# A change to a kernel

A Trainium2 kernel in raw Bass. Each change is traced through the code before it is run; then its result is given, and at the end why.

## The inputs

From the reference program:

~~~python
D_MODEL = 2048
BATCH = 1
SEQ = 512
DEPTH = 1
CHUNK = 64
D_MIX = D_MODEL
SB_HEADS = 8
SB_HEAD_DIM = 128
D_SB = SB_HEADS * SB_HEAD_DIM
POOL_WINDOWS = (2, 4, 8, 16)
POOL_GROUPS = len(POOL_WINDOWS)
D_POOL = D_MIX - D_SB
POOL_GROUP = D_POOL // POOL_GROUPS
D_IN = 4 * D_SB + 2 * D_POOL
Q_BLOCK = 128
EPS = 1e-6
kernel_name = "hybrid_stickbreak_pool_block"
_drawn_inputs = setup_inputs
def setup_inputs(seed: int = 0) -> dict:
    key = jax.random.key(seed)
    ks = jax.random.split(key, 8)
    x = jax.random.normal(ks[0], (BATCH, SEQ, D_MODEL), jnp.float32)
    pre_norm_gain = 1.0 + 0.05 * jax.random.normal(ks[1], (DEPTH, D_MODEL), jnp.float32)
    w_in = jax.random.normal(ks[2], (DEPTH, D_MODEL, D_IN), jnp.float32) * D_MODEL ** -0.5
    w_pool = jax.random.normal(ks[3], (DEPTH, POOL_GROUPS, POOL_GROUP, POOL_GROUP), jnp.float32) * POOL_GROUP ** -0.5
    pool_scale = 1.0 + 0.1 * jax.random.normal(ks[4], (DEPTH, D_POOL), jnp.float32)
    w_out = jax.random.normal(ks[5], (DEPTH, D_MIX, D_MODEL), jnp.float32) * D_MIX ** -0.5
    post_norm_gain = 1.0 + 0.05 * jax.random.normal(ks[6], (DEPTH, D_MODEL), jnp.float32)
    return {"x": x, "pre_norm_gain": pre_norm_gain, "w_in": w_in, "w_pool": w_pool,
            "pool_scale": pool_scale, "w_out": w_out, "post_norm_gain": post_norm_gain}
def setup_inputs(seed=0):
    import zlib
    import numpy as np
    out = dict(_drawn_inputs(seed))
    spreads = {}
    factors = {}
    for name, (base, spread) in spreads.items():
        noise = np.random.default_rng([zlib.crc32(name.encode()), seed]).standard_normal(out[name].shape)
        drawn = base * np.exp(spread * noise) if base else spread * noise
        out[name] = __import__('jax').numpy.asarray(drawn.astype(out[name].dtype))
    for name, factor in factors.items():
        out[name] = (out[name] * factor).astype(out[name].dtype)
    return out
~~~

## The kernel

This version passes the check below. Parts that the changes do not touch are left out, as marked.

~~~python
from contextlib import ExitStack
import concourse.bass as bass
from concourse import mybir
F32 = mybir.dt.float32
F32R = mybir.dt.float32r
ACT = mybir.ActivationFunctionType
ALU = mybir.AluOpType
AX_X = mybir.AxisListType.X
P = 128
BANK = 512
SEQ = 512
D = 2048
KT = D // P
HEADS = 8
# ... lines 15 to 19 left out
TT = SEQ // P
CHUNK = 2048
KC = CHUNK // BANK
KK = KT // KC
# ... lines 24 to 34 left out
HALF = SEQ // 2
KH = KT // 2
OPERAND = KH * SEQ
QUARTER = KH * P
UNITS = HEAD_CHUNKS // 2
UNIT_KINDS = PER_HEAD
LAST_UNIT = UNITS - 1
# ... lines 42 to 45 left out
RAW_SLOTS = 7
# ... lines 47 to 49 left out
ROLE = [[3, 2, 0, 5, 4, 6, 1]]
# ... lines 51 to 53 left out
OUT_KK = (0, 2, 3, 1)
MIX_ORDER = (0, 1, 2, 3, 8, 9, 10, 11, 12, 13, 4, 5, 6, 14, 15, 7)
# ... lines 56 to 76 stand in the diff
    return ROLE[LAST_UNIT][j % RAW_SLOTS]
def late_slot(t):
    r = t % LATE_SLOTS
    return half_slot(r + 1) if r < RAW_SLOTS else r
def slot_turns():
    landed = [0] * LATE_SLOTS
    turn = {}
    def lands(key, slot):
# ... lines 85 to 97 left out
def hybrid_layer(nc, xT, x, pre_gain, w_v, w_heads, w_pool, pool_scale, w_out, post_gain, out):
    with ExitStack() as ctx:
        def sb(name, shape, dt=F32, scope=ctx):
            return scope.enter_context(nc.sbuf_tensor(name, shape, dt))
        def sem(name):
            return ctx.enter_context(nc.semaphore(name))
# ... lines 104 to 109 left out
        mix = sb("mix", [P, KT * SEQ])
# ... lines 111 to 125 left out
        ones_col = sb("ones_col", [P, 1])
        pre_gain_col = sb("pre_gain_col", [P, KT])
# ... lines 128 to 134 stand in the diff
        neg_not_first = sb("neg_not_first", [P, 1])
        half, row_root = ms_col[:, 0:1], ss_col[:, 0:1]
# ... lines 137 to 146 left out
        with ExitStack() as outs:
            post_gain_rows = sb("post_gain_rows", [P, D], scope=outs)
# ... lines 149 to 174 left out
            work = sb("work", [P, SEQ], scope=heads)
# ... lines 176 to 193 left out
        ps = ctx.enter_context(nc.psum_tensor("ps", [P, 8 * BANK], F32))
        def bank(i):
            return ps[:, i * BANK:(i + 1) * BANK]
        scores = ps[:, 0:TRI_COLS]
        Y = 3
        ACC = 4
        POOL = 6
# ... lines 201 to 208 stand in the diff
        gain_loaded = sem("gain_loaded")
        scale_loaded = sem("scale_loaded")
# ... lines 211 to 213 left out
        raw_loaded = [sem(f"raw_loaded{i}") for i in range(LATE_SLOTS)]
# ... lines 215 to 267 left out
        y_free = sem("y_free")
# ... lines 269 to 286 left out
        o_chunk_done = sem("o_chunk_done")
        rows_done = sem("rows_done")
        rows_free = sem("rows_free")
        rows_squared = sem("rows_squared")
# ... lines 291 to 294 left out
        s_summed = sem("s_summed")
        s_hi_done = sem("s_hi_done")
        s_split = sem("s_split")
        s3_hi_done = sem("s3_hi_done")
        s3_split = sem("s3_split")
        late_hi_done = sem("late_hi_done")
# ... lines 301 to 308 stand in the diff
        half_set = sem("half_set")
        root_ready = sem("root_ready")
# ... lines 311 to 319 left out
        FINAL = [(i * D // FINAL_PIECES, (i + 1) * D // FINAL_PIECES) for i in range(FINAL_PIECES)]
        LAST_ROW = TAIL_ROWS[-1]
        beside = ps[:, (ACC + 2) * BANK:(ACC + 2) * BANK + 1]
        last_tile = ps[:, (ACC + 1) * BANK:(ACC + 2) * BANK + 1]
        def rows_part(s, a, b):
# ... lines 325 to 336 stand in the diff
                return raw_slot(raw_lo if lo else raw, slot)
# ... lines 338 to 353 stand in the diff
            return a_ops[:, a:a + 2 * SEQ].rearrange(
                "p (k t) -> p k t", k=2)[:, :, lo * HALF:(lo + 1) * HALF]
        def s3_operand(lo, q):
            a = 4 * q * SEQ
            return a_ops[:, a:a + 4 * SEQ].rearrange(
                "p (k t) -> p k t", k=2)[:, :, lo * SEQ + HALF:(lo + 1) * SEQ]
        def mix_pair(q, half, tok):
            k = half * KH + 2 * q
# ... lines 362 to 371 left out
        def late_hi(t):
            if t < LAST:
                return hi_slot(t)
            a = OP_AT[1] * OPERAND + (t - LAST) * QUARTER
            return a_ops[:, a:a + QUARTER]
# ... lines 377 to 385 left out
        def mix_part(k, lo):
            a = (2 * k + lo) * SEQ
            return a_ops[:, a:a + SEQ]
# ... lines 389 to 412 left out
        def _(sp):
# ... lines 414 to 450 left out
            def load_b(u, p):
# ... lines 452 to 454 left out
                slot = ROLE[u][p]
# ... lines 456 to 459 left out
            for p, last in ((1, 9), (0, 10), (4, 11), (3, 12), (5, 13)):
                sp.wait_ge(step_done, last + 1)
                load_b(0, p)
            for u in range(LAST_UNIT):
                i, r = u // UNIT_KINDS, u % UNIT_KINDS
                if r == 3:
                    sp.wait_ge(y_done, 2 * i + 1)
                    load_wp(2 * i)
                for freed, p in enumerate(LOAD_ORDER):
                    sp.wait_ge(step_done, step_of(u, freed) + 1)
                    if r == 3 and freed == 3:
                        sp.wait_ge(pool_done, 2 * i + 1)
                        load_wp(2 * i + 1)
                    load_b(u + 1, p)
            def load_half(j):
                slot = half_slot(j)
                a = j % 2 * QUARTER
                sp.dma_start(raw_slot(raw, slot),
# ... lines 478 to 489 stand in the diff
            sp.wait_ge(o_split, 1)
            load_half(RAW_SLOTS)
            for t in range(RAW_SLOTS - 1):
                sp.wait_ge(o_split, t + 2)
                load_late(t)
            sp.wait_ge(o_split, OUT_HALVES)
            load_late(RAW_SLOTS - 1)
            sp.wait_ge(o_chunk_done, KK)
            sp.dma_start(post_gain_rows[:, :],
# ... lines 499 to 501 left out
            sp.wait_ge(s_split, 3 * PAIRS)
            load_late(RAW_SLOTS + 2)
            for t in range(LATE_SLOTS, LATE_STEPS + 4):
# ... lines 505 to 511 stand in the diff
            for s in ROW_ORDER:
                for a, b in FINAL:
                    stored += 1
                    sp.wait_ge(final_done, stored)
                    sp.dma_start(out[s][:, a:b], rows_part(s, a, b)).then_inc(out_stored, 16)
            sp.wait_ge(out_stored, 16 * stored)
        @block.scalar
        def _(act):
            act.dma_start(pre_gain_col[:, :], pre_gain).then_inc(gain_loaded, 16)
            act.preload_act_table_set("natural_log_exp_and_others")
            def x_hi_of(i):
# ... lines 523 to 526 left out
                act.activation(x_hi[i % X_SLOTS][:, :], mix_tile(k), ACT.Copy,
                               scale=pre_gain_col[:, k:k + 1]).then_inc(x_hi_done, 1)
            def w_hi_of(g):
                u, p = (g - V_STEPS) // PRODUCTS, (g - V_STEPS) % PRODUCTS
                slot = step_slot(g)
# ... lines 532 to 843 left out
            def s_hi_of(q, op):
                act.wait_ge(o_chunk_done, op)
                if op == 3:
                    act.wait_ge(s_summed, 3 * PAIRS + 2 * q + 2)
                    src = sum_pair(o_sum[q % 2])
                else:
                    act.wait_ge(s_summed, 3 * q + op)
# ... lines 851 to 867 stand in the diff
                    act.wait_ge(step_done, STEPS)
                    if t == HI_SLOTS - 1:
                        act.wait_ge(s_split, 3 * PAIRS)
# ... lines 871 to 919 stand in the diff
                s_hi_of(q, 2)
# ... lines 921 to 924 left out
            for t in range(LAST - 2):
                late_hi_of(t + 2)
                if t + 2 >= LAST - PAIRS:
                    late_hi_of(t + 2 + PAIRS)
# ... lines 929 to 950 stand in the diff
            dve.memset(ones_col[:, :], 1.0).then_inc(vec_const, 1)
# ... lines 952 to 958 left out
            def x_lo_of(i):
                k = V_ORDER[i]
                dve.wait_ge(x_hi_done, i + 1)
                dve.scalar_tensor_tensor(x_lo[i % X_SLOTS][:, :], mix_tile(k), pre_gain_col[:, k:k + 1],
                                         x_hi[i % X_SLOTS][:, :].bitcast(F32),
                                         ALU.mult, ALU.subtract).then_inc(x_split, 1)
            def w_lo_of(g):
                dve.wait_ge(w_hi_done, g + 1)
                slot = step_slot(g)
# ... lines 968 to 1347 left out
            def s_sums(q):
# ... lines 1349 to 1359 left out
                dve.scalar_tensor_tensor(sum_pair(o_sum[1]), sum_pair(o_sum[0]), -1.0, a11,
                                         ALU.mult, ALU.subtract).then_inc(s_summed, 1)
                dve.tensor_tensor(a21, a11, a21, ALU.subtract).then_inc(s_summed, 1)
            def s4_sums(q):
                t = sum_pair(o_sum[q % 2])
                dve.wait_ge(s_split, 2 * PAIRS + max(q - 1, 0))
                dve.tensor_tensor(t, mix_pair(q, 1, 1), mix_pair(q, 1, 0), ALU.subtract).then_inc(s_summed, 1)
                dve.wait_ge(s_summed, 3 * PAIRS + 2 * q + 1)
                dve.tensor_tensor(t, t, mix_pair(q, 0, 1), ALU.add).then_inc(s_summed, 1)
            def s_lo_of(q, op):
                dve.wait_ge(s_hi_done, 2 * PAIRS + q + 1 if op == 3 else 2 * q + op)
                src = o_sum[q % 2] if op == 3 else o_sum[op - 1]
                dve.tensor_tensor(s_operand(1, op, q), sum_pair(src), s_operand(0, op, q).bitcast(F32),
                                  ALU.subtract).then_inc(s_split, 1)
            def s3_lo_of(q):
                dve.wait_ge(s3_hi_done, q + 1)
                dve.tensor_tensor(s3_operand(1, q), mix_pair(q, 0, 1), s3_operand(0, q).bitcast(F32),
                                  ALU.subtract).then_inc(s3_split, 1)
            def late_lo_of(t):
# ... lines 1379 to 1433 stand in the diff
                                  ALU.add).then_inc(out_ms_ready, 1)
# ... lines 1435 to 1442 left out
                    late_lo_of(q)
# ... lines 1444 to 1454 stand in the diff
                if t == 0:
# ... lines 1456 to 1484 stand in the diff
                    if s in TAIL_ROWS:
                        dve.wait_ge(tail_loaded[s], 16)
                        residual = tail_rows(s, a, b)
                    else:
                        t = LATE_STEPS + 2 * n + a // QUARTER
                        dve.wait_ge(raw_loaded[late_slot(t)], TURN["late", t])
                        residual = late_raw(t)[:, a % QUARTER:a % QUARTER + b - a]
                    rows = rows_part(s, a, b)
                    dve.scalar_tensor_tensor(rows, rows, out_rstd[:, s:s + 1], residual,
# ... lines 1494 to 1519 stand in the diff
            pool.iota(positions[:, :], [[1, MAX_WINDOW]], base=1, channel_multiplier=0,
# ... lines 1521 to 1535 left out
            def add_b(u, p, done):
                slot = ROLE[u][p]
# ... lines 1538 to 1541 left out
                pool.dma_start(raw_slot(raw, slot), w_heads[unit_chunks(u)[1]][:, a:a + QUARTER],
                               accum_op=ALU.add).then_inc(done, 16)
            add_b(0, 1, t1_summed)
            add_b(0, 4, t3_summed)
            for u in range(UNITS):
# ... lines 1547 to 1557 left out
                if u < LAST_UNIT:
# ... lines 1559 to 1573 stand in the diff
                                   ALU.pow).then_inc(out_rstd_ready, 1)
            row_rstd(0, ROW_ORDER[0])
            row_rstd(1, ROW_ORDER[1])
            pool.wait_ge(out_summed, 6)
            pool.wait_ge(half_set, 1)
# ... lines 1579 to 1585 stand in the diff
        def _(pe):
            def three(dst, sta, mov, first, last):
                pe.matmul(dst, sta[0], mov[0], start=first, stop=False, skip_group_check=True)
                pe.matmul(dst, sta[0], mov[1], start=False, stop=False, skip_group_check=True)
                return pe.matmul(dst, sta[1], mov[0], start=False, stop=last, skip_group_check=True)
            def both(pair, a, b):
                return pair[0][:, a:b], pair[1][:, a:b]
            def values_step(i):
                slot = i % RAW_SLOTS
                hi, lo = hi_slot(i), raw_slot(raw_lo, slot)
                xh, xl = x_hi[i % X_SLOTS], x_lo[i % X_SLOTS]
                if i == 0:
# ... lines 1598 to 1605 left out
                    for g in range(2):
                        pe.wait_ge(*((w0_split, 1) if g == 0 else (w_split, 1)))
                        for s in range(TT):
                            cols = slice(g * BANK, (g + 1) * BANK)
# ... lines 1610 to 1729 left out
            def pool_tiles(z):
# ... lines 1731 to 1734 left out
                for t in range(2):
                    mm = three(bank(POOL + t), both((wp_hi, wp_lo), t * P, (t + 1) * P),
                               both((mixed_hi, mixed_lo), 0, SEQ), z % 2 == 0, z % 2 == 1)
                mm.then_inc(pool_done, 1)
            for u in range(UNITS):
                i, r = u // UNIT_KINDS, u % UNIT_KINDS
                h0, h1 = 2 * i, 2 * i + 1
                for p in range(PRODUCTS):
# ... lines 1743 to 1757 left out
                    if r == 4:
                        if p == 1:
# ... lines 1760 to 1771 stand in the diff
            def mix_needed(c):
                pe.wait_ge(mix_split, (4, 8, 15, 16)[c])
# ... lines 1774 to 1818 stand in the diff
                    return a_ops[:, a:a + P], a_ops[:, a + HALF:a + HALF + P]
                k = tile + (KH if p in (5, 6) else 0)
# ... lines 1821 to 1857 stand in the diff
                    if i == 0:
                        pe.wait_ge(late_split, SPLIT_AT[t] + 1)
                    mm = form_tile(t, i)
                mm.then_inc(c11_done, 1)
def kernel(x, pre_norm_gain, w_in, w_pool, pool_scale, w_out, post_norm_gain):
# ... lines 1863 to 1865 left out
    x, w_in, w_out = np.asarray(x)[0], np.asarray(w_in)[0], np.asarray(w_out)[0]
# ... lines 1867 to 1893 left out
~~~

## The check

Each version is built for the chip and then run in the instruction-level simulator with its race detector on. The run must end, and the outputs must be finite and agree with the reference within bounds. A version can fail by a data race, a semaphore race, a deadlock, NaN or inf, wrong values, a read of memory that it has not written, or a refusal by the build. The simulator fills memory that was never written with NaN and refuses most reads of bytes that still belong to an earlier tile.

## Change 1, to the kernel above

~~~diff
--- before.py
+++ after.py
@@ -56,21 +56,28 @@
 OUT_HALVES = 2 * KK
 OUT_SLOTS = 4
 PAIRS = KH // 2
-LATE = [("plain", q) for q in range(2 * PAIRS)]
-LATE += [(p, q) for q in range(PAIRS) for p in (0, 1, 2, 6)]
-LATE += [(4, 0), (4, 1), (3, 0), (4, 2), (4, 3)] + [(3, q) for q in range(1, PAIRS)]
-LATE += [(5, q) for q in range(PAIRS)]
+PARTS = {"A": PAIRS // 2, "B": PAIRS}
+LATE = [("A", 0, 0), ("A", 0, 1)]
+LATE += [("A", p, q) for q in range(PARTS["A"]) for p in (1, 2, 6)]
+LATE += [("A", p, q) for p in (4, 5, 3) for q in range(PARTS["A"])]
+LATE += [("B", p, q) for q in range(PAIRS) for p in (0, 1, 2, 6)]
+LATE += [("B", p, q) for p, q in ((4, 0), (4, 1), (3, 0), (4, 2), (4, 3), (3, 1), (3, 2), (3, 3))]
+LATE += [("B", 5, q) for q in range(PAIRS)]
 LATE_STEPS = len(LATE)
 LATE_SLOTS = 10
 LATE_OF = {kind: t for t, kind in enumerate(LATE)}
-LAST = LATE_OF[5, 0]
+LAST = LATE_OF["B", 5, 0]
 SPLIT_ORDER = list(range(LAST - PAIRS)) + [t for q in range(PAIRS) for t in (LAST - PAIRS + q, LAST + q)]
 SPLIT_AT = {t: n for n, t in enumerate(SPLIT_ORDER)}
-FORM = 2 * PAIRS
 ROW_ORDER = (2, 3, 0, 1)
 TAIL_ROWS = (0, 1)
 QUADRANT = 32
 QUADRANTS = P // QUADRANT
+COLUMNS = ((0, BANK), (BANK, BANK + HALF), (BANK + HALF, 2 * BANK), (2 * BANK, 3 * BANK), (3 * BANK, D))
+BLOCKS = len(COLUMNS)
+A0, A1, B0, B1 = range(1, BLOCKS)
+def late_end(g, p):
+    return LATE_OF[g, p, PARTS[g] - 1]
 def step_of(u, p):
     return V_STEPS + PRODUCTS * u + p
 def half_slot(j):
@@ -128,7 +135,7 @@
         pool_scale_col = sb("pool_scale_col", [P, 2 * GROUPS])
         count_fix = sb("count_fix", [P, GROUPS * MAX_WINDOW])
         positions = sb("positions", [P, MAX_WINDOW])
-        out_ss = sb("out_ss", [P, TT * 4])
+        out_ss = sb("out_ss", [P, TT * BLOCKS])
         out_ms = sb("out_ms", [P, TT])
         out_rstd = sb("out_rstd", [P, TT])
         not_first = sb("not_first", [P, 1])
@@ -201,8 +208,15 @@
         V_BANK = ((ACC, ACC + 1, 2, 0), (1, Y, POOL, POOL + 1))
         def product_bank(g):
             return bank(ACC + g % 2)
-        def rows_bank(dc, s):
-            return bank((ACC if dc % 2 == 0 else 0) + s)
+        def rows_bank(s):
+            return bank(ACC + s)
+        A_BANK = {0: 0, 2: 0, 5: 0, 1: 1, 3: 1, 6: 2, 4: 3}
+        def a_bank(p):
+            return bank(A_BANK[p])
+        def a_tile(p, i):
+            return a_bank(p)[:, i * HALF:(i + 1) * HALF]
+        def by_token_tile(t):
+            return t.rearrange("p (i c) -> p i c", i=2)
         FORM_BANK = {0: ACC, 5: ACC, 1: ACC + 2, 3: ACC + 2, 2: 0, 4: 0, 6: 2}
         def form_bank(p, i):
             return bank(FORM_BANK[p] + i)
@@ -301,8 +315,10 @@
         late_split = sem("late_split")
         late_done = sem("late_done")
         late_summed = sem("late_summed")
-        late_t1 = [sem(f"late_t1_{q}") for q in range(PAIRS)]
-        late_t3 = [sem(f"late_t3_{q}") for q in range(PAIRS)]
+        late_t1 = {(g, q): sem(f"late_t1_{g}{q}") for g in PARTS for q in range(PARTS[g])}
+        late_t3 = {(g, q): sem(f"late_t3_{g}{q}") for g in PARTS for q in range(PARTS[g])}
+        a_kept = sem("a_kept")
+        a_joined = sem("a_joined")
         kept = sem("kept")
         joined = sem("joined")
         c11_done = sem("c11_done")
@@ -325,12 +341,20 @@
             at = (KH + 2 * s) * SEQ + a if a < D // 2 else 2 * s * SEQ + a - D // 2
             return mix[:, at:at + b - a]
         def rows_tile_of(s, dc):
-            return rows_part(s, dc * BANK, (dc + 1) * BANK)
+            return rows_part(s, *COLUMNS[dc])
+        def a_rows(i, dc):
+            at = (KH + 4 * i) * SEQ
+            a, b = COLUMNS[dc]
+            return by_token_tile(mix[:, at:at + 4 * SEQ])[:, :, a:b]
         def ss_at(s, dc):
-            return 4 * s + (0, 1, 3, 2)[dc]
-        FORM_TILES = ((2, 2), (2, 3), (3, 2), (3, 3), (0, 3), (1, 3), (0, 2), (1, 2))
+            return BLOCKS * s + (0, 1, 2, 4, 3)[dc]
+        ROW_TILES = [(s, 0) for s in range(TT)]
+        ROW_TILES += [(2, A0), (3, A0), (2, A1), (3, A1), (0, A0), (1, A0), (0, A1), (1, A1)]
+        ROW_TILES += [(2, B0), (2, B1), (3, B0), (3, B1), (0, B1), (1, B1), (0, B0), (1, B0)]
+        A_SECOND, A_FIRST = ROW_TILES[4:8], ROW_TILES[8:12]
+        B_SECOND = ROW_TILES[12:16]
         def rows_count(s, dc):
-            return TT * dc + s + 1 if dc < 2 else 2 * TT + FORM_TILES.index((s, dc)) + 1
+            return ROW_TILES.index((s, dc)) + 1
         def late_raw(t, lo=False):
             slot = late_slot(t)
             if slot < RAW_SLOTS:
@@ -338,16 +362,23 @@
             if slot < RAW_SLOTS + 2:
                 return raw_slot(raw_more_lo if lo else raw_more, slot - RAW_SLOTS)
             return (raw_last_lo if lo else raw_last)[:, :]
-        def out_weights_of(dc, q):
+        def late_weights_of(g, col, half, q):
+            if g == "A":
+                chunk = w_out[KK + half * PARTS["A"] + q].rearrange("p (k c) -> p k c", k=KC)
+                return chunk[:, :, col * HALF:(col + 1) * HALF]
+            q += half * PAIRS
             a = q % 2 * QUARTER
-            return w_out[KK * dc + q // 2][:, a:a + QUARTER]
+            return w_out[KK * (2 + col) + q // 2][:, a:a + QUARTER]
+        def late_place(t):
+            raw_t = late_raw(t)
+            return raw_t.rearrange("p (k c) -> p k c", k=KC) if LATE[t][0] == "A" else raw_t
         def tail_rows(s, a, b):
             return x_rows[:, s * D + a:s * D + b]
         def late_base(t):
-            kind, q = LATE[t]
-            if kind == "plain":
-                return out_weights_of(1, q)
-            return out_weights_of(2 if kind in (0, 1, 5, 6) else 3, q if kind in (0, 1, 4) else PAIRS + q)
+            g, p, q = LATE[t]
+            return late_weights_of(g, int(p in (2, 3, 4)), int(p not in (0, 1, 4)), q)
+        SUMS = {("A", q): 2 * q + 1 for q in range(PARTS["A"])}
+        SUMS.update({("B", q): 2 * (PARTS["A"] + q) + 1 for q in range(PAIRS)})
         OP_AT = {1: 4, 2: 5, 3: 6}
         def s_operand(lo, op, q):
             a = OP_AT[op] * OPERAND + 2 * q * SEQ
@@ -478,12 +509,12 @@
                              w_out[OUT_KK[j // 2]][:, a:a + QUARTER]).then_inc(raw_loaded[slot], 16)
             def load_late(t):
                 if t < LATE_STEPS:
-                    src = late_base(t)
+                    dst, src = late_place(t), late_base(t)
                 else:
                     n = t - LATE_STEPS
                     a = n % 2 * QUARTER
-                    src = x[ROW_ORDER[n // 2]][:, a:a + QUARTER]
-                sp.dma_start(late_raw(t), src).then_inc(raw_loaded[late_slot(t)], 16)
+                    dst, src = late_raw(t), x[ROW_ORDER[n // 2]][:, a:a + QUARTER]
+                sp.dma_start(dst, src).then_inc(raw_loaded[late_slot(t)], 16)
             for j in range(RAW_SLOTS):
                 sp.wait_ge(step_done, step_of(LAST_UNIT, j) + 1)
                 load_half(j)
@@ -505,7 +536,7 @@
                 sp.wait_ge(late_done, t - LATE_SLOTS + 1)
                 load_late(t)
                 if t == LATE_STEPS - 1:
-                    sp.wait_ge(late_done, LATE_OF[2, PAIRS - 1] + 1)
+                    sp.wait_ge(late_done, late_end("B", 2) + 1)
                     for s in TAIL_ROWS:
                         sp.dma_start(tail_rows(s, 0, D), x[s]).then_inc(tail_loaded[s], 16)
             stored = 0
@@ -851,17 +882,17 @@
                     src = sum_pair(o_sum[op - 1])
                 act.activation(s_operand(0, op, q), src, ACT.Copy).then_inc(s_hi_done, 1)
             def s3_hi_of(q):
-                act.wait_ge(late_done, PAIRS)
+                act.wait_ge(o_chunk_done, KK)
                 act.wait_ge(s_summed, 3 * q + 3)
                 act.activation(s3_operand(0, q), mix_pair(q, 0, 1), ACT.Copy).then_inc(s3_hi_done, 1)
             def late_hi_of(t):
-                kind, q = LATE[t]
-                if kind == 1:
-                    act.wait_ge(late_t1[q], 16)
-                elif kind == 4:
-                    act.wait_ge(late_t3[q], 16)
-                elif kind in (2, 6):
-                    act.wait_ge(late_summed, 2 * q + (2, 6).index(kind) + 1)
+                g, p, q = LATE[t]
+                if p == 1:
+                    act.wait_ge(late_t1[g, q], 16)
+                elif p == 4:
+                    act.wait_ge(late_t3[g, q], 16)
+                elif p in (2, 6):
+                    act.wait_ge(late_summed, SUMS[g, q] + (2, 6).index(p))
                 else:
                     act.wait_ge(raw_loaded[late_slot(t)], TURN["late", t])
                 if t < HI_SLOTS:
@@ -871,49 +902,62 @@
                 elif t < LAST:
                     act.wait_ge(late_done, t - HI_SLOTS + 1)
                 else:
-                    act.wait_ge(late_done, LATE_OF[1, PAIRS - 1] + 1)
+                    act.wait_ge(late_done, late_end("B", 1) + 1)
                 act.activation(late_hi(t), late_raw(t), ACT.Copy).then_inc(late_hi_done, 1)
             def rows_square(s, dc):
                 n = rows_count(s, dc)
                 if dc == 0:
                     act.wait_ge(*((rows_done, s + 1) if s < TT - 1 else (o_chunk_done, KK)))
-                    src = rows_bank(dc, s)
-                elif dc == 1:
-                    act.wait_ge(*((rows_done, TT + s) if s < TT - 1 else (late_done, FORM)))
-                    src = rows_bank(dc, s)
-                elif (s, dc) in ((0, 2), (1, 2)):
+                    src = rows_bank(s)
+                elif (s, dc) in A_FIRST and dc == A1:
+                    act.wait_ge(late_done, late_end("A", 3) + 1)
+                    src = a_tile(3, s)
+                elif dc in (A0, A1):
+                    act.wait_ge(a_joined, 5 if (s, dc) in A_FIRST else 3 if dc == A0 else 4)
+                    src = rows_tile_of(s, dc)
+                elif s < 2 and dc == B0:
                     act.wait_ge(c11_done, s + 1)
                     src = form_bank(5, s)
-                elif (s, dc) in ((0, 3), (1, 3)):
-                    act.wait_ge(late_done, LATE_OF[3, PAIRS - 1] + 1)
+                elif s < 2:
+                    act.wait_ge(late_done, late_end("B", 3) + 1)
                     src = form_bank(3, s)
                 else:
-                    act.wait_ge(joined, 6 + FORM_TILES.index((s, dc)) + 1)
+                    act.wait_ge(joined, 6 + B_SECOND.index((s, dc)) + 1)
                     src = rows_tile_of(s, dc)
                 if n > 1:
                     act.wait_ge(rows_squared, n - 1)
                 at = ss_at(s, dc)
-                junk = work[:, :]
-                if (s, dc) == (LAST_ROW, 2):
+                junk = work[:, 0:COLUMNS[dc][1] - COLUMNS[dc][0]]
+                if (s, dc) == (LAST_ROW, B0):
                     act.wait_ge(root_set, 1)
                     act.activation(cumsum[:, 0:BANK + 1], last_tile, ACT.Square, scale=float(D) ** -0.5,
                                    accum_out=out_ms[:, s:s + 1]).then_inc(rows_squared, 1)
-                elif (s, dc) == (0, 3):
+                elif (s, dc) in ((0, A1), (0, B1)):
                     act.activation(junk, src, ACT.Square, scale=not_first[:, 0:1],
                                    accum_out=out_ss[:, at:at + 1]).then_inc(rows_squared, 1)
                 else:
                     act.activation(junk, src, ACT.Square,
                                    accum_out=out_ss[:, at:at + 1]).then_inc(rows_squared, 1)
+            def a_keep_of(p):
+                if p in (0, 2):
+                    act.wait_ge(late_done, late_end("A", p) + 1)
+                    if p == 0:
+                        act.wait_ge(s_summed, 5 * PAIRS)
+                    act.activation(a_rows(p // 2, A0), by_token_tile(a_bank(p)), ACT.Copy).then_inc(a_kept, 1)
+                else:
+                    act.wait_ge(a_joined, 1)
+                    act.activation(a_rows(1, A1), by_token_tile(a_bank(1)), ACT.Copy,
+                                   scale=-1.0).then_inc(a_kept, 1)
             def keep_of(p, i):
                 if p == 0:
-                    act.wait_ge(late_done, LATE_OF[p, PAIRS - 1] + 1)
+                    act.wait_ge(late_done, late_end("B", 0) + 1)
                 else:
                     act.wait_ge(joined, 2 + i + 1)
                 act.wait_ge(s3_split, PAIRS)
                 if p == 0:
-                    act.activation(rows_tile_of(i, 3), form_bank(0, i), ACT.Copy).then_inc(kept, 1)
-                else:
-                    act.activation(rows_tile_of(2 + i, 3), form_bank(1, i), ACT.Copy,
+                    act.activation(rows_tile_of(i, B1), form_bank(0, i), ACT.Copy).then_inc(kept, 1)
+                else:
+                    act.activation(rows_tile_of(2 + i, B1), form_bank(1, i), ACT.Copy,
                                    scale=-1.0).then_inc(kept, 1)
             for q in range(PAIRS):
                 s_hi_of(q, 1)
@@ -929,22 +973,31 @@
                 if t == 0:
                     for s in range(TT):
                         rows_square(s, 0)
-                if PAIRS <= t < 2 * PAIRS:
-                    s3_hi_of(t - PAIRS)
-                if t == FORM:
-                    for s in range(TT):
-                        rows_square(s, 1)
-                if t == LATE_OF[0, PAIRS - 1] + 1:
+                if t == late_end("A", 0) + 1:
+                    a_keep_of(0)
+                if t < PAIRS:
+                    s3_hi_of(t)
+                if t == late_end("A", 2) + 1:
+                    a_keep_of(2)
+                if t == late_end("A", 6) + 1:
+                    a_keep_of(1)
+                if t == late_end("A", 4) + 1:
+                    for tile in A_SECOND:
+                        rows_square(*tile)
+                if t == late_end("A", 3) + 1:
+                    for tile in A_FIRST:
+                        rows_square(*tile)
+                if t == late_end("B", 0) + 1:
                     keep_of(0, 0)
                     keep_of(0, 1)
-                if t == LATE_OF[6, PAIRS - 1] + 1:
+                if t == late_end("B", 6) + 1:
                     keep_of(1, 0)
                     keep_of(1, 1)
-                if t == LATE_OF[4, PAIRS - 1] + 1:
-                    for n in range(4):
-                        rows_square(*FORM_TILES[n])
-            for n in range(4, 8):
-                rows_square(*FORM_TILES[n])
+                if t == late_end("B", 4) + 1:
+                    for tile in B_SECOND:
+                        rows_square(*tile)
+            for tile in ROW_TILES[-4:]:
+                rows_square(*tile)
         @block.vector
         def _(dve):
             dve.memset(neg_half[:, :], -0.5).then_inc(vec_const, 1)
@@ -1379,55 +1432,79 @@
                 dve.wait_ge(late_hi_done, SPLIT_AT[t] + 1)
                 dve.tensor_tensor(late_raw(t, True), late_raw(t), late_hi(t).bitcast(F32),
                                   ALU.subtract).then_inc(late_split, 1)
-            def late_sum(p, q):
-                t = LATE_OF[p, q]
+            def late_sum(g, p, q):
+                t = LATE_OF[g, p, q]
                 dve.wait_ge(raw_loaded[late_slot(t)], TURN["late", t])
                 if p == 2:
-                    dve.wait_ge(late_t1[q], 16)
-                else:
-                    dve.wait_ge(late_summed, 2 * q + 1)
+                    dve.wait_ge(late_t1[g, q], 16)
+                else:
+                    dve.wait_ge(late_summed, SUMS[g, q])
                 dve.tensor_tensor(late_raw(t), late_raw(t), late_raw(t - 1), ALU.add).then_inc(late_summed, 1)
             def rows_gain(s, dc):
-                gain = post_gain_rows[:, dc * BANK:(dc + 1) * BANK]
+                gain = post_gain_rows[:, COLUMNS[dc][0]:COLUMNS[dc][1]]
                 dst = rows_tile_of(s, dc)
                 dve.wait_ge(rows_squared, rows_count(s, dc))
-                if dc < 2:
-                    src = rows_bank(dc, s)
-                elif (s, dc) in ((0, 2), (1, 2)):
+                if dc == 0:
+                    src = rows_bank(s)
+                elif s < 2 and dc == A1:
+                    src = a_tile(3, s)
+                elif s < 2 and dc == B0:
                     src = form_bank(5, s)
-                elif (s, dc) in ((0, 3), (1, 3)):
+                elif s < 2 and dc == B1:
                     src = form_bank(3, s)
                 else:
                     src = dst
-                if (s, dc) in ((0, 3), (1, 3)):
+                if s < 2 and dc in (A1, B1):
                     dve.scalar_tensor_tensor(dst, src, neg_not_first[:, 0:1] if s == 0 else -1.0, gain,
                                              ALU.mult, ALU.mult).then_inc(rows_free, 1)
                 else:
                     dve.tensor_tensor(dst, src, gain, ALU.mult).then_inc(rows_free, 1)
+            def a_join_h():
+                dve.wait_ge(late_done, late_end("A", 2) + 1)
+                dve.wait_ge(a_kept, 2)
+                p1 = by_token_tile(a_bank(1))
+                dve.tensor_tensor(p1, p1, a_rows(1, A0), ALU.add).then_inc(a_joined, 1)
+            def a_join_f():
+                dve.wait_ge(late_done, late_end("A", 6) + 1)
+                dve.wait_ge(a_joined, 1)
+                f = a_rows(1, A0)
+                dve.tensor_tensor(f, by_token_tile(a_bank(6)), f, ALU.add).then_inc(a_joined, 1)
+            def a_join_second():
+                dve.wait_ge(late_done, late_end("A", 4) + 1)
+                dve.wait_ge(a_joined, 2)
+                dve.wait_ge(a_kept, 3)
+                f, g, p4 = a_rows(1, A0), a_rows(1, A1), by_token_tile(a_bank(4))
+                dve.tensor_tensor(f, p4, f, ALU.add).then_inc(a_joined, 1)
+                dve.tensor_tensor(g, g, p4, ALU.subtract).then_inc(a_joined, 1)
+            def a_join_c11():
+                dve.wait_ge(late_done, late_end("A", 5) + 1)
+                dve.wait_ge(a_kept, 1)
+                e = a_rows(0, A0)
+                dve.tensor_tensor(e, by_token_tile(a_bank(5)), e, ALU.add).then_inc(a_joined, 1)
             def join_e2(i):
-                dve.wait_ge(late_done, LATE_OF[2, PAIRS - 1] + 1)
+                dve.wait_ge(late_done, late_end("B", 2) + 1)
                 dve.wait_ge(kept, i + 1)
-                e = rows_tile_of(i, 3)
+                e = rows_tile_of(i, B1)
                 dve.tensor_tensor(e, form_bank(2, i), e, ALU.add).then_inc(joined, 1)
             def join_f(i):
-                dve.wait_ge(late_done, LATE_OF[6, PAIRS - 1] + 1)
-                dve.tensor_tensor(rows_tile_of(2 + i, 2), form_bank(6, i), rows_tile_of(i, 3),
+                dve.wait_ge(late_done, late_end("B", 6) + 1)
+                dve.tensor_tensor(rows_tile_of(2 + i, B0), form_bank(6, i), rows_tile_of(i, B1),
                                   ALU.add).then_inc(joined, 1)
             def join_h(i):
-                dve.wait_ge(late_done, LATE_OF[1, PAIRS - 1] + 1)
+                dve.wait_ge(late_done, late_end("B", 1) + 1)
                 dve.wait_ge(joined, i + 1)
-                dve.tensor_tensor(form_bank(1, i), form_bank(1, i), rows_tile_of(i, 3),
+                dve.tensor_tensor(form_bank(1, i), form_bank(1, i), rows_tile_of(i, B1),
                                   ALU.add).then_inc(joined, 1)
             def join_second(i):
-                dve.wait_ge(late_done, LATE_OF[4, PAIRS - 1] + 1)
+                dve.wait_ge(late_done, late_end("B", 4) + 1)
                 dve.wait_ge(joined, 6)
                 dve.wait_ge(kept, 2 + i + 1)
-                f, g = rows_tile_of(2 + i, 2), rows_tile_of(2 + i, 3)
+                f, g = rows_tile_of(2 + i, B0), rows_tile_of(2 + i, B1)
                 dve.tensor_tensor(f, form_bank(4, i), f, ALU.add).then_inc(joined, 1)
                 dve.tensor_tensor(g, g, form_bank(4, i), ALU.subtract).then_inc(joined, 1)
             def row_mean(s):
-                dve.wait_ge(rows_squared, rows_count(s, 3))
-                dve.tensor_reduce(out_ms[:, s:s + 1], out_ss[:, 4 * s:4 * s + 4], AX_X,
+                dve.wait_ge(rows_squared, rows_count(s, B1))
+                dve.tensor_reduce(out_ms[:, s:s + 1], out_ss[:, BLOCKS * s:BLOCKS * (s + 1)], AX_X,
                                   ALU.add).then_inc(out_summed, 1)
                 dve.wait_ge(out_summed, s - 1)
                 dve.tensor_scalar(out_ms[:, s:s + 1], out_ms[:, s:s + 1], 1.0 / D, EPS, ALU.mult,
@@ -1444,11 +1521,12 @@
             dve.memset(half, 0.5).then_inc(half_set, 1)
             dve.wait_ge(rows_gain_loaded, 16)
             for t in range(LAST - 2):
-                if LATE[t + 2][0] == 1:
-                    late_sum(2, LATE[t + 2][1])
-                if LATE[t + 2][0] == 2:
-                    late_sum(6, LATE[t + 2][1])
-                if t == LATE_OF[2, PAIRS - 1] + 1:
+                g, p, q = LATE[t + 2]
+                if p == 1:
+                    late_sum(g, 2, q)
+                if p == 2:
+                    late_sum(g, 6, q)
+                if t == late_end("B", 2) + 1:
                     join_e2(0)
                     join_e2(1)
                 late_lo_of(t + 2)
@@ -1456,29 +1534,39 @@
                     dve.wait_ge(s_summed, 5 * PAIRS)
                     for s in range(TT):
                         rows_gain(s, 0)
-                if PAIRS <= t < 2 * PAIRS:
-                    s3_lo_of(t - PAIRS)
-                if t == FORM:
-                    for s in range(TT):
-                        rows_gain(s, 1)
-                if t == LATE_OF[2, PAIRS - 1] + 1:
+                if t < PAIRS:
+                    s3_lo_of(t)
+                if t == late_end("A", 2) + 1:
+                    a_join_h()
+                if t == late_end("A", 6) + 1:
+                    a_join_f()
+                if t == late_end("A", 4) + 1:
+                    a_join_second()
+                if t == late_end("A", 5) + 1:
+                    a_join_c11()
+                    for tile in A_SECOND:
+                        rows_gain(*tile)
+                if t == late_end("A", 3) + 1:
+                    for tile in A_FIRST:
+                        rows_gain(*tile)
+                if t == late_end("B", 2) + 1:
                     join_h(0)
                     join_h(1)
-                if t == LATE_OF[6, PAIRS - 1] + 1:
+                if t == late_end("B", 6) + 1:
                     join_f(0)
                     join_f(1)
-                if t == LATE_OF[4, PAIRS - 1] + 1:
+                if t == late_end("B", 4) + 1:
                     join_second(0)
                     join_second(1)
                 if t + 2 >= LAST - PAIRS:
                     late_lo_of(t + 2 + PAIRS)
-            for n in range(4):
-                rows_gain(*FORM_TILES[n])
+            for tile in B_SECOND:
+                rows_gain(*tile)
             row_mean(2)
             row_mean(3)
             def row_final(s):
                 n = ROW_ORDER.index(s)
-                for dc in range(TT):
+                for dc in range(BLOCKS):
                     dve.wait_ge(rows_free, rows_count(s, dc))
                 dve.wait_ge(out_rstd_ready, n + 1)
                 for a, b in FINAL:
@@ -1494,26 +1582,26 @@
                                              ALU.mult, ALU.add).then_inc(final_done, 1)
             row_final(2)
             for i in range(2):
-                rows_gain(i, 3)
+                rows_gain(i, B1)
             row_final(3)
             for n, s in enumerate(TAIL_ROWS):
-                dve.tensor_reduce(out_ms[:, s:s + 1], out_ss[:, 4 * s:4 * s + 3], AX_X,
+                dve.tensor_reduce(out_ms[:, s:s + 1], out_ss[:, BLOCKS * s:BLOCKS * s + BLOCKS - 1], AX_X,
                                   ALU.add).then_inc(out_summed, 1)
                 dve.wait_ge(out_summed, 2 + 2 * n + 1)
                 dve.tensor_scalar(out_ms[:, s:s + 1], out_ms[:, s:s + 1], D * EPS, None,
                                   ALU.add).then_inc(out_summed, 1)
             s = TAIL_ROWS[0]
             dve.wait_ge(out_summed, 6)
-            dve.wait_ge(rows_squared, rows_count(s, 2))
-            dve.tensor_scalar(out_ms[:, s:s + 1], out_ss[:, 4 * s + 3:4 * s + 4],
+            dve.wait_ge(rows_squared, rows_count(s, B0))
+            dve.tensor_scalar(out_ms[:, s:s + 1], out_ss[:, BLOCKS * (s + 1) - 1:BLOCKS * (s + 1)],
                               out_ms[:, s:s + 1], 1.0 / D, ALU.add,
                               ALU.mult).then_inc(out_ms_ready, 1)
-            rows_gain(s, 2)
+            rows_gain(s, B0)
             dve.wait_ge(root_ready, 1)
-            dve.wait_ge(rows_free, rows_count(0, 3))
+            dve.wait_ge(rows_free, rows_count(0, B1))
             dve.tensor_copy(beside, row_root).then_inc(root_set, 1)
             row_final(s)
-            rows_gain(LAST_ROW, 2)
+            rows_gain(LAST_ROW, B0)
             row_final(LAST_ROW)
         @block.gpsimd
         def _(pool):
@@ -1559,15 +1647,15 @@
                     add_b(u + 1, 4, t3_summed)
             pool.wait_ge(weights_exp, HEADS)
             mask(weights_masked)
-            def add_late(p, q):
-                t = LATE_OF[p, q]
+            def add_late(g, p, q):
+                t = LATE_OF[g, p, q]
                 pool.wait_ge(raw_loaded[late_slot(t)], TURN["late", t])
-                pool.dma_start(late_raw(t), out_weights_of(3, q if p == 1 else PAIRS + q),
-                               accum_op=ALU.add).then_inc((late_t1 if p == 1 else late_t3)[q], 16)
-            for q in range(PAIRS):
-                add_late(1, q)
-            for q in range(PAIRS):
-                add_late(4, q)
+                pool.dma_start(late_place(t), late_weights_of(g, 1, int(p == 4), q),
+                               accum_op=ALU.add).then_inc((late_t1 if p == 1 else late_t3)[g, q], 16)
+            for g in PARTS:
+                for p in (1, 4):
+                    for q in range(PARTS[g]):
+                        add_late(g, p, q)
             def row_rstd(n, s):
                 pool.wait_ge(out_ms_ready, n + 1)
                 pool.tensor_tensor(out_rstd[:, s:s + 1], out_ms[:, s:s + 1], neg_half[:, 0:1],
@@ -1579,7 +1667,7 @@
             pool.tensor_tensor(row_root, out_ms[:, LAST_ROW:LAST_ROW + 1], half,
                                ALU.pow).then_inc(root_ready, 1)
             row_rstd(2, TAIL_ROWS[0])
-            pool.wait_ge(rows_squared, rows_count(LAST_ROW, 2))
+            pool.wait_ge(rows_squared, rows_count(LAST_ROW, B0))
             pool.tensor_tensor(out_rstd[:, LAST_ROW:LAST_ROW + 1], out_ms[:, LAST_ROW:LAST_ROW + 1],
                                neg_half[:, 0:1], ALU.pow).then_inc(out_rstd_ready, 1)
         @block.tensor
@@ -1760,12 +1848,12 @@
                             qk(h1)
                         if p == 4:
                             pool_tiles(2 * i + 1)
-            def rows_tile(dc, s, c):
-                slot = (KK * dc + c) % OUT_SLOTS
+            def rows_tile(s, c):
+                slot = c % OUT_SLOTS
                 hi, lo = out_weights(0, slot), out_weights(1, slot)
                 for k in range(KC):
                     tile = OUT_KK[c] * KC + k
-                    mm = three(rows_bank(dc, s), both((mix_part(tile, 0), mix_part(tile, 1)), s * P, (s + 1) * P),
+                    mm = three(rows_bank(s), both((mix_part(tile, 0), mix_part(tile, 1)), s * P, (s + 1) * P),
                                both((hi, lo), k * BANK, (k + 1) * BANK),
                                c == 0 and k == 0, c == KK - 1 and k == KC - 1)
                 return mm
@@ -1774,45 +1862,28 @@
             pe.wait_ge(o_split, 2)
             mix_needed(0)
             pe.wait_ge(combined, 4 * UNITS - 1)
-            rows_tile(0, 0, 0)
+            rows_tile(0, 0)
             suffix_sums(HEADS - 1)
             pe.wait_ge(combined, 4 * UNITS)
-            rows_tile(0, 1, 0)
+            rows_tile(1, 0)
             pe.wait_ge(o_split, 4)
             mix_needed(1)
-            rows_tile(0, 0, 1)
-            rows_tile(0, 1, 1)
+            rows_tile(0, 1)
+            rows_tile(1, 1)
             weighted_values(HEADS - 1)
             pe.wait_ge(pool_free, 2 * GROUPS)
-            rows_tile(0, 2, 0)
-            rows_tile(0, 3, 0).then_inc(o_chunk_done, 1)
-            rows_tile(0, 2, 1)
-            rows_tile(0, 3, 1).then_inc(o_chunk_done, 1)
+            rows_tile(2, 0)
+            rows_tile(3, 0).then_inc(o_chunk_done, 1)
+            rows_tile(2, 1)
+            rows_tile(3, 1).then_inc(o_chunk_done, 1)
             for c in range(2, KK):
                 pe.wait_ge(o_split, 2 * (c + 1))
                 mix_needed(c)
                 for s in range(TT):
-                    mm = rows_tile(0, s, c)
+                    mm = rows_tile(s, c)
                     if c == KK - 1 and s < TT - 1:
                         mm.then_inc(rows_done, 1)
                 mm.then_inc(o_chunk_done, 1)
-            def late_weights(t, k):
-                cols = slice(k * BANK, (k + 1) * BANK)
-                return late_hi(t)[:, cols], late_raw(t, True)[:, cols]
-            def plain_step(t):
-                q = LATE[t][1]
-                pe.wait_ge(late_split, t + 1)
-                for s in range(TT):
-                    if t == 0 and s == Y:
-                        pe.wait_ge(y_free, HEADS)
-                    for k in range(2):
-                        tile = 2 * q + k
-                        mm = three(rows_bank(1, s),
-                                   both((mix_part(tile, 0), mix_part(tile, 1)), s * P, (s + 1) * P),
-                                   late_weights(t, k), t == 0 and k == 0, t == FORM - 1 and k == 1)
-                    if t == FORM - 1 and s < TT - 1:
-                        mm.then_inc(rows_done, 1)
-                mm.then_inc(late_done, 1)
             def form_operand(p, tile, i):
                 if p in OP_AT:
                     a = OP_AT[p] * OPERAND + tile * SEQ + i * P
@@ -1821,37 +1892,60 @@
                 a = i * P + (HALF if p in (4, 6) else 0)
                 return both((mix_part(k, 0), mix_part(k, 1)), a, a + P)
             def form_tile(t, i):
-                p, q = LATE[t]
+                _, p, q = LATE[t]
                 for k in range(2):
-                    mm = three(form_bank(p, i), form_operand(p, 2 * q + k, i), late_weights(t, k),
+                    cols = slice(k * BANK, (k + 1) * BANK)
+                    mm = three(form_bank(p, i), form_operand(p, 2 * q + k, i),
+                               (late_hi(t)[:, cols], late_raw(t, True)[:, cols]),
                                p in (0, 1, 2, 4, 6) and q == 0 and k == 0,
                                p in (3, 4, 5, 6) and q == PAIRS - 1 and k == 1)
                 return mm
-            def form_step(t):
-                p, q = LATE[t]
+            def a_step(t):
+                _, p, q = LATE[t]
+                pe.wait_ge(late_split, SPLIT_AT[t] + 1)
+                if q == 0:
+                    if p == 1:
+                        pe.wait_ge(s_split, 2 * PAIRS)
+                    if p == 2:
+                        pe.wait_ge(s_split, 2 * PAIRS)
+                        pe.wait_ge(a_kept, 1)
+                    if p == 3:
+                        pe.wait_ge(s_split, 3 * PAIRS)
+                        pe.wait_ge(a_kept, 3)
+                    if p == 4:
+                        pe.wait_ge(s3_split, PAIRS)
+                        pe.wait_ge(y_free, HEADS)
+                    if p == 5:
+                        pe.wait_ge(a_kept, 2)
+                for i in range(2):
+                    for k in range(KC):
+                        cols = slice(k * HALF, (k + 1) * HALF)
+                        mm = three(a_tile(p, i), form_operand(p, KC * q + k, i),
+                                   (late_hi(t)[:, cols], late_raw(t, True)[:, cols]),
+                                   p in (0, 1, 4, 5, 6) and q == 0 and i == 0 and k == 0,
+                                   p in (2, 3, 4, 5, 6) and q == PARTS["A"] - 1 and k == KC - 1)
+                mm.then_inc(late_done, 1)
+            def b_step(t):
+                _, p, q = LATE[t]
                 pe.wait_ge(late_split, SPLIT_AT[t] + 1)
                 if q == 0:
                     if p in (0, 1):
                         pe.wait_ge(rows_free, TT)
-                    if p in (1, 2):
-                        pe.wait_ge(s_split, 2 * PAIRS)
                     if p == 2:
-                        pe.wait_ge(rows_free, TT + 2)
-                    if p == 6:
-                        pe.wait_ge(rows_free, 2 * TT)
+                        pe.wait_ge(rows_free, rows_count(*A_FIRST[-1]))
+                    if p in (2, 6):
+                        pe.wait_ge(a_joined, 5)
                     if p == 3:
-                        pe.wait_ge(s_split, 3 * PAIRS)
                         pe.wait_ge(kept, 4)
                         pe.wait_ge(joined, 4)
                     if p == 4:
-                        pe.wait_ge(s3_split, PAIRS)
                         pe.wait_ge(joined, 2)
                 form_tile(t, 0)
                 form_tile(t, 1).then_inc(late_done, 1)
-            for t in range(FORM):
-                plain_step(t)
-            for t in range(FORM, LAST):
-                form_step(t)
+            for t in range(LATE_OF["B", 0, 0]):
+                a_step(t)
+            for t in range(LATE_OF["B", 0, 0], LAST):
+                b_step(t)
             pe.wait_ge(kept, 2)
             for i in range(2):
                 for t in range(LAST, LATE_STEPS):
~~~

### Trace

1. Hunks in order.
- Constants: `LATE` becomes A steps t0–13 and B steps t14–41. `LATE_STEPS`=42, `LAST`=38. `COLUMNS` has five blocks.
- `out_ss` grows from 16 to 20 columns.
- PSUM: `A_BANK` puts group A in banks 0–3, two 256-column token tiles per bank.
- Semaphores: `late_t1`/`late_t3` per group, plus `a_kept` and `a_joined`.
- Row helpers: `a_rows`, `ROW_TILES`, `ss_at`, `rows_count`. Weights: `late_weights_of`, `late_place`, `SUMS`.
- SP: loads use `late_place`; tail wait renamed.
- ACT: `s3_hi_of` wait, `late_hi_of`, squares, `a_keep_of`, loop triggers.
- DVE: `late_sum`, gains, four A joins, triggers, tail indices.
- Pool: `add_late` order. PE: `plain_step` removed, `a_step` and `b_step` added.

2. Schedule. A0 is t0,1; q=0 gives p1,2,6 at t2,3,4; q=1 at t5,6,7; p4 t8,9; p5 t10,11; p3 t12,13. B quads fill t14–29, the eight mixed steps t30–37, B5 t38–41. `late_end`: A0=1, A2=6, A6=7, A4=9, A5=11, A3=13; B0=26, B1=27, B2=28, B6=29, B4=34. The loop runs t=0..35, so every trigger (largest 35) is reached.

3. Weights. For A, `w_out[KK + half*2 + q]` is [128,2048] = four k tiles × 512; the slice keeps 256 columns, so [128,4,256]=1024 elements, matching `late_raw`. The PE takes `k*HALF` slices and operand tile `KC*q + k`, 0..7. B reduces to the old expression: col 1 for p 2,3,4, half 1 for p 2,3,5,6.

4. Does A need sign-flipped second columns from the host, whose preparation has no hunk? T1 is B11+B12, T2=B22+T1, T4=B21+T2, T3=B12+B22, all sums. The operand line computes `o_sum[1]` = -`o_sum[0]` - A11, so S1+S2=-A11. H = p0+p2+p1 has B11 coefficient A11+S1+S2=0 and B12 coefficient -A11. Output A1 is -(H+p3), which gives +A11·B12. C21 = p6+p0+p2+p4: the B12 coefficient A22+S2+S3 must vanish, then B11 gets A21. No data sign is required.

5. Joins. Bank 0 holds p0; `a_keep_of(0)` saves it. p2 has no start flag, so it adds: bank 0 = E2, saved in `a_rows(1, A0)`. `a_join_h` makes bank 1 = H; `a_keep_of(1)` saves -H; p3 adds onto bank 1. `a_join_f` adds p6 to E2, p4 goes to f and is subtracted from g. p5 restarts bank 0 and joins saved p0. Algebra agrees with B.

6. Start flags. A start clears `has_written` over the whole bank, which now holds two tiles. `p in (0,1,4,5,6) and q == 0 and i == 0 and k == 0` gives one start per bank; tile i=1 then overwrites cleared bits, the first idiom of the Trainium skill's PSUM page. A start at i=1 would have broken tile 0 at q=1, but there is none. For p3, bank 1 bits stay set from p1, and DVE writes do not change them, so it adds onto H.

7. PE ordering against readers. p2 waits `a_kept` 1; p5 waits 2; p3 waits 3, which implies `a_joined` 1. p4 on bank 3 waits `y_free`. B p2 (banks 0,1) waits `rows_free` 12 and `a_joined` 5; B p6 (banks 2,3) waits `a_joined` 5, past the bank 2 read (2) and bank 3 reads (3,4). B p0 and p1 on banks 4–7 wait `rows_free` 4.

8. S3 overwrites `mix_part` tiles 0..7, tokens from 256. Might a product still need A21? `s3_hi_of` waits `o_chunk_done` KK; afterwards p0 reads tokens 0–255 and p6 reads tiles 8–15. p4 wants S3 and waits `s3_split`. Closed.

9. `a_rows` places i at (8+4i)*SEQ with pitch 1024, equal to `rows_part` for s=2i, 2i+1. These are mix tiles 8–15; `act.wait_ge(s_summed, 5 * PAIRS)` covers the last sums. B rows in tiles 0–7 keep the `s3_split` wait.

10. Deadlock search. ACT t=2 keep(0) needs `late_done` 2; t=7 keep(2) needs 7, with hi(9) already issued. DVE t=7 join_h needs `a_kept` 2. ACT t=8 needs `a_joined` 1. DVE t=8 join_f. At t=10 DVE needs `a_kept` 3, then ACT squares need 3 and 4; DVE needs hi(12), issued before the squares. At t=12 join_c11 precedes the A_SECOND gains. At t=14 ACT squares need `a_joined` 5 and `late_done` 14; PE has splits to 16. No cycle. Last part: hi(38) at t=32 needs `late_done` 28, reached by B1 at t27.

11. `late_summed`: DVE order is A2q0, A6q0, A2q1, A6q1, then B; `SUMS` 1,3,5,7,9,11 matches. `late_sum` of t=3 comes at loop t=0, before hi(3) at ACT t=1. Pool adds go A1, A4, B1, B4, in rising t; SP load t waits `late_done` t-9, so B4 at t30 needs 21. No crossing.

12. Same-engine hazards on DVE: join_f waits `a_joined` 1, second waits 2, gains wait `rows_squared`, whose squares waited the joins. `rows_free` order 4, 8, 12, 16, 18, 19, 20 matches `rows_count`.

13. `out_ss`: B0 sits at index 4, B1 at 3. Row 2 and 3 means reduce five after counts 14 and 16. Tail rows reduce four, after gains waited counts 17 and 18; row 0 then adds index 4 after 19. Token 0 is masked for (0,A1) as for (0,B1); A0 token 0 uses only p0+p5.

14. Two tiles in one bank again: after square 11, ACT reads bank 1 columns 256–511 for (1,A1) while DVE's gain for (0,A1) reads columns 0–255. Nothing orders them. The Trainium skill's PSUM page counts read against read in one bank and quadrant as a collision on silicon. Neither side writes those bytes, so a detector of conflicting accesses has no write to pair; whether this check models two readers is not in the printed lines. This stays open.

15. Operand legality: each A join has one PSUM and one SBUF input, fp32 out, equal [128,2,256] shapes. Growth is 16 bytes plus six semaphores; totals cannot be formed. The bodies of `slot_turns` and HI_SLOTS are left out.

16. Weighing: values, flags, counts and order close. The riskiest new access is p3 adding onto bank 1 after DVE and ACT touched it, closed by `pe.wait_ge(a_kept, 3)`. The only remaining fault is the reader pair on bank 1, a possible bank conflict. The forecast is a pass, with B as the alternative.

Verdict before the run: it passes the check (chance of passing: 66 in 100).

### Result

The version failed with a data race.

~~~text
PsumBankConflict: PSUM bank conflict (core 0): Activation READ(ps) and the earlier DVE READ(ps) both use PSUM bank 1, partitions 0-31, and nothing orders them: the earlier instruction is DVE instruction #707 and engine Activation is only synchronized with DVE instructions through #701.
Prior Instruction I-3595 : DVE TensorScalarPtr wait:S[rows_squared]>=11 out=[dt.float32@mix_set+4864:[[8192, 128], [1, 256]]] in=[dt.float32@ps_set+512:[[4096, 128], [1, 256]], dt.float32@neg_not_first_set:[[1, 128], [1, 1]], dt.float32@post_gain_rows_set+768:[[2048, 128], [1, 256]]] op0=AluOpType.mult reverse0=False op1=AluOpType.mult reverse1=False apply_transpose=False is_tensor_scalar_addr=False is_scalar_tensor_tensor=True is_tensor_tensor_scan=False negate_second_output=False  update:S[rows_free]++1
Current Instruction I-1872 : ACT Activation wait:S[rows_squared]>=11 out=[dt.float32@work_set:[[512, 128], [1, 256]], dt.float32@out_ss_set+7:[[20, 128], [1, 1]]] in=[dt.float32@ps_set+768:[[4096, 128], [1, 256]], 0, 1, 0] func=ActivationFunctionType.Square  update:S[rows_squared]++1
~~~

## Trying a fix

Step 14 found it. Prior I-3595 is the DVE gain of (0,A1), `ps_set+512`, after count 11; current I-1872 is the ACT square of (1,A1), `ps_set+768`. Both read bank 1. ACT knows DVE through #701, not #707. The gain must await square 12.

~~~diff
--- before.py
+++ after.py
@@ -1444,5 +1444,5 @@
                 gain = post_gain_rows[:, COLUMNS[dc][0]:COLUMNS[dc][1]]
                 dst = rows_tile_of(s, dc)
-                dve.wait_ge(rows_squared, rows_count(s, dc))
+                dve.wait_ge(rows_squared, rows_count(1 if s < 2 and dc == A1 else s, dc))
                 if dc == 0:
                     src = rows_bank(s)
~~~

Both bank 1 gains now wait for `rows_squared` 12, so both squares have finished reading. Square 12 needs only count 11, `late_done` 14 and earlier joins, never a gain of A_FIRST, so no cycle arises. Square 13 waits for 12, so the count stays ordered. The other PSUM squares and gains use one bank per tile. What remains is a second fault behind the first, perhaps in left-out lines or in values. Chance of passing: 86 in 100.

The patched version passed the check.

The run confirms that waiting for square 12 removes the conflict and that nothing else fails the check; the patched version was not run on a chip. It cures the fault and gives up only the overlap of the (0,A1) gain with the (1,A1) square. The forecast's "one bank per tile" is false for the `(LAST_ROW, B0)` square: `last_tile` also takes the first column of the next bank.

## Why change 1 failed

The rule is on the Trainium skill's PSUM page: two engines that access one bank and 32-partition quadrant at the same time collide, two reads included. In the passing kernel each row tile of dc 1 had a whole bank, so waiting for the tile's own square was enough.

A chip would be at risk too: by that page, colliding reads raise `PSUM_COLLISION` and mostly return wrong data. Whether they overlap in a given execution depends on timing and was not tried on a chip.

The trace in hindsight. Step 14 left the pair open because "a detector of conflicting accesses has no write to pair". That assumed the check looks only for a writer. Together with the equal waits, `rows_count(0, A1)` = 11 and n-1 = 11 for row 1, the rule it quoted showed before the run that the kernel is not safe on a chip; that the check enforces the rule is shown by the message. Step 16 then called the pair only a possible conflict and forecast a pass, although no wait orders the two reads, and the check reports a pair that nothing orders.

Step 12 asked whether each gain follows its own square. It did not ask which other square reads the same bank.

Step 6 says "one start per bank". Bank 0 gets two, from p0 and from p5, as step 5 itself implies; the second is safe behind `pe.wait_ge(a_kept, 2)`.

To carry over. When a change packs two tiles that had their own PSUM banks into one bank, look at the accesses to the whole bank, not just to each tile. Any two accesses by different engines that share a 32-partition quadrant of it must be ordered, one way or the other. Two reads of disjoint columns are a conflict too when nothing orders them.
